# Two-layer HGRN2 and Conformer block with DeepNorm and squared-ReLU feed-forward

A Trainium2 kernel in Tile, and a series of changes to it. Each change is traced through the code, then its result is given.

The kernel processes 1024 tokens in two halves of 512. It first runs a gated recurrence over eight heads, then a feed-forward layer, a causal depthwise convolution mixer and a second feed-forward layer. Each projection is three fp32r matmuls on high and low parts, with weights streamed through the FIFO `Slots` objects `wa`, `wb` and `wv` in an order planned in advance. In the pool `mid` the list `steps` interleaves feed-forward chunks, pointwise products and `convolve` generators, which `Background.pump` advances one step at a time by a cost credit earned by matmul time. The residual tiles `y` and the convolution outputs `ct` share the two 16 KiB slots of `ypool`, and `kept` in DRAM holds the residual meanwhile. Tile dependencies and slot releases order the engines, and the tiles of a tag are first written in code order.

## The reference

~~~python
import jax, jax.numpy as jnp
from jax import lax
import numpy as np
D_MODEL = 1024
BATCH = 1
SEQ = 1024
DEPTH = 2
N_MIXERS = 2
N_A_LAYERS = (DEPTH + 1) // 2
N_B_LAYERS = DEPTH // 2
HGRN_EXPAND = 128
HGRN_HEADS = D_MODEL // HGRN_EXPAND
HGRN_HEAD_K = HGRN_EXPAND
HGRN_HEAD_V = D_MODEL // HGRN_HEADS
HGRN_CHUNK = 32
CONV_WIDTH = 31
D_FF = 4 * D_MODEL
DEEPNORM_ALPHA = (2.0 * DEPTH) ** 0.25
DEEPNORM_BETA = (8.0 * DEPTH) ** -0.25
LN_EPS = 1e-5
RMS_EPS = 1e-6
GATE_EPS = 1e-6
kernel_name = "hgrn2_conformer_interleaved_deepnorm"
def layer_norm(x, g, b):
    x32 = x.astype(jnp.float32)
    mu = jnp.mean(x32, axis=-1, keepdims=True)
    var = jnp.mean(jnp.square(x32 - mu), axis=-1, keepdims=True)
    y = (x32 - mu) * lax.rsqrt(var + LN_EPS) * g.astype(jnp.float32) + b.astype(jnp.float32)
    return y.astype(x.dtype)
def chunkwise_gated_recurrence(q, k, v, b):
    C = q.shape[-2]
    causal = jnp.tril(jnp.ones((C, C), dtype=bool))[:, :, None]
    def step(S, inp):
        qc, kc, vc, bc = inp
        diff = bc[..., :, None, :] - bc[..., None, :, :]
        decay = jnp.where(causal, jnp.exp(jnp.where(causal, diff, 0.0)), 0.0)
        scores = jnp.einsum('bhtd,bhsd,bhtsd->bhts', qc, kc, decay)
        o = (jnp.einsum('bhts,bhsv->bhtv', scores, vc)
             + jnp.einsum('bhtd,bhdv->bhtv', qc * jnp.exp(bc), S))
        b_last = bc[..., -1:, :]
        S = (jnp.exp(b_last)[..., 0, :, None] * S
             + jnp.einsum('bhsd,bhsv->bhdv', kc * jnp.exp(b_last - bc), vc))
        return S, o
    S0 = jnp.zeros(q.shape[1:3] + (q.shape[-1], v.shape[-1]), jnp.float32)
    _, o = lax.scan(step, S0, (q, k, v, b))
    return o
def hgrn2_mixer(h, w_in, lb, norm_g, w_out):
    B_, S_, D = h.shape
    H, dk, dv, C = HGRN_HEADS, HGRN_HEAD_K, HGRN_HEAD_V, HGRN_CHUNK
    nC = S_ // C
    proj = h @ w_in
    q, fz, v, g = jnp.split(proj, 4, axis=-1)
    q = jax.nn.silu(q.astype(jnp.float32))
    lb32 = lb.astype(jnp.float32)
    f = lb32 + (1.0 - lb32) * jax.nn.sigmoid(fz.astype(jnp.float32))
    log_f = jnp.log(jnp.maximum(f, GATE_EPS))
    k = 1.0 - f
    def to_chunks(t, d):
        return t.astype(jnp.float32).reshape(B_, nC, C, H, d).transpose(1, 0, 3, 2, 4)
    qc, kc, vc = to_chunks(q, dk), to_chunks(k, dk), to_chunks(v, dv)
    bc = jnp.cumsum(to_chunks(log_f, dk), axis=-2)
    o = chunkwise_gated_recurrence(qc, kc, vc, bc)
    o = o.transpose(1, 0, 3, 2, 4).reshape(B_, S_, H, dv)
    o = o * lax.rsqrt(jnp.mean(jnp.square(o), axis=-1, keepdims=True) + RMS_EPS)
    o = o * norm_g.astype(jnp.float32).reshape(H, dv)
    o = o.reshape(B_, S_, D) * jax.nn.silu(g.astype(jnp.float32))
    return o.astype(h.dtype) @ w_out
def conformer_conv_mixer(h, w_pw1, b_pw1, w_dw, b_dw, ln_g, ln_b, w_pw2, b_pw2):
    u = h @ w_pw1 + b_pw1
    a, gate = jnp.split(u, 2, axis=-1)
    u = a * jax.nn.sigmoid(gate)
    u = lax.conv_general_dilated(
        u, w_dw[:, None, :].astype(u.dtype), window_strides=(1,), padding=[(CONV_WIDTH - 1, 0)],
        dimension_numbers=('NWC', 'WIO', 'NWC'), feature_group_count=D_MODEL) + b_dw
    u = jax.nn.silu(layer_norm(u, ln_g, ln_b))
    return u @ w_pw2 + b_pw2
def setup_inputs(seed: int = 0) -> dict:
    key = jax.random.key(seed)
    ks = jax.random.split(key, 20)
    D, F, K = D_MODEL, D_FF, CONV_WIDTH
    beta = DEEPNORM_BETA
    def nrm(k, shape, scale):
        return jax.random.normal(k, shape, jnp.float32) * scale
    x = nrm(ks[0], (BATCH, SEQ, D), 1.0)
    ln_mix_g = 1.0 + nrm(ks[1], (DEPTH, D), 0.02)
    ln_mix_b = nrm(ks[2], (DEPTH, D), 0.02)
    ln_ffn_g = 1.0 + nrm(ks[3], (DEPTH, D), 0.02)
    ln_ffn_b = nrm(ks[4], (DEPTH, D), 0.02)
    ffn_w1 = nrm(ks[5], (DEPTH, D, F), D ** -0.5 * beta)
    ffn_w2 = nrm(ks[6], (DEPTH, F, D), F ** -0.5 * beta)
    col_scale = jnp.concatenate([jnp.ones((2 * D,), jnp.float32), jnp.full((D,), beta, jnp.float32),
                                 jnp.ones((D,), jnp.float32)])
    a_w_in = nrm(ks[7], (N_A_LAYERS, D, 4 * D), D ** -0.5) * col_scale
    a_lb_logits = nrm(ks[8], (N_A_LAYERS, D), 0.5)
    a_norm_g = 1.0 + nrm(ks[9], (N_A_LAYERS, D), 0.02)
    a_w_out = nrm(ks[10], (N_A_LAYERS, D, D), D ** -0.5 * beta)
    b_w_pw1 = nrm(ks[11], (N_B_LAYERS, D, 2 * D), D ** -0.5)
    b_b_pw1 = nrm(ks[12], (N_B_LAYERS, 2 * D), 0.02)
    b_w_dw = nrm(ks[13], (N_B_LAYERS, K, D), K ** -0.5)
    b_b_dw = nrm(ks[14], (N_B_LAYERS, D), 0.02)
    b_ln_g = 1.0 + nrm(ks[15], (N_B_LAYERS, D), 0.02)
    b_ln_b = nrm(ks[16], (N_B_LAYERS, D), 0.02)
    b_w_pw2 = nrm(ks[17], (N_B_LAYERS, D, D), D ** -0.5 * beta)
    b_b_pw2 = nrm(ks[18], (N_B_LAYERS, D), 0.02)
    return {"x": x, "ln_mix_g": ln_mix_g, "ln_mix_b": ln_mix_b, "ln_ffn_g": ln_ffn_g, "ln_ffn_b": ln_ffn_b,
            "ffn_w1": ffn_w1, "ffn_w2": ffn_w2,
            "a_w_in": a_w_in, "a_lb_logits": a_lb_logits, "a_norm_g": a_norm_g, "a_w_out": a_w_out,
            "b_w_pw1": b_w_pw1, "b_b_pw1": b_b_pw1, "b_w_dw": b_w_dw, "b_b_dw": b_b_dw,
            "b_ln_g": b_ln_g, "b_ln_b": b_ln_b, "b_w_pw2": b_w_pw2, "b_b_pw2": b_b_pw2}
def reference(x, ln_mix_g, ln_mix_b, ln_ffn_g, ln_ffn_b, ffn_w1, ffn_w2,
              a_w_in, a_lb_logits, a_norm_g, a_w_out,
              b_w_pw1, b_b_pw1, b_w_dw, b_b_dw, b_ln_g, b_ln_b, b_w_pw2, b_b_pw2):
    lb_soft = jax.nn.softmax(a_lb_logits.astype(jnp.float32), axis=0)
    lb_all = jnp.cumsum(lb_soft, axis=0) - lb_soft[0]
    for i in range(DEPTH):
        j = i // N_MIXERS
        if i % N_MIXERS == 0:
            mix = hgrn2_mixer(x, a_w_in[j], lb_all[j], a_norm_g[j], a_w_out[j])
        else:
            mix = conformer_conv_mixer(x, b_w_pw1[j], b_b_pw1[j], b_w_dw[j], b_b_dw[j],
                                       b_ln_g[j], b_ln_b[j], b_w_pw2[j], b_b_pw2[j])
        x = layer_norm(DEEPNORM_ALPHA * x + mix, ln_mix_g[i], ln_mix_b[i])
        ff = jnp.square(jax.nn.relu(x @ ffn_w1[i])) @ ffn_w2[i]
        x = layer_norm(DEEPNORM_ALPHA * x + ff, ln_ffn_g[i], ln_ffn_b[i])
    return x
_drawn_inputs = setup_inputs
def setup_inputs(seed=0):
    import zlib
    import numpy as np
    out = dict(_drawn_inputs(seed))
    spreads = {}
    factors = {'a_norm_g': 8.0,
     'b_b_pw1': 8.0,
     'b_b_dw': 7.133,
     'b_ln_g': 8.0,
     'b_ln_b': 8.0,
     'b_b_pw2': 4.16}
    for name, (base, spread) in spreads.items():
        noise = np.random.default_rng([zlib.crc32(name.encode()), seed]).standard_normal(out[name].shape)
        drawn = base * np.exp(spread * noise) if base else spread * noise
        out[name] = __import__('jax').numpy.asarray(drawn.astype(out[name].dtype))
    for name, factor in factors.items():
        out[name] = (out[name] * factor).astype(out[name].dtype)
    return out
~~~

## The kernel

This version passes the check below.

~~~python
from contextlib import ExitStack
import concourse.bass as bass
import concourse.tile as tile
from concourse import mybir
from concourse.masks import make_identity
F32 = mybir.dt.float32
F32R = mybir.dt.float32r
I32 = mybir.dt.int32
AF = mybir.ActivationFunctionType
ALU = mybir.AluOpType
PSUM = bass.MemoryType.PSUM
P = 128
D = 1024
S = 1024
KB = D // P
H = 8
HT = 512
NTB = HT // P
TAPS = 31
PAD = TAPS - 1
NFC = 8
ALPHA = 4.0 ** 0.25
LN_EPS = 1e-5
RMS_EPS = 1e-6
GATE_EPS = 1e-6
NG, LB, BPW1, BDW, CLG, CLB, TAP = 0, 8, 16, 32, 40, 48, 56
NPAR = TAP + KB * TAPS
SKEW0, SKEW1 = 4, 4
NPOOL = 11
RATES = {"P": 0.65, "U": 0.5, "D": 0.5}
SEQ = (
    "P00 P01 U04 P02 D04 P03 U05 P04 D05 P05 U06 D06 P06 U07 D07 R.2 P07 P10 P11 F0 P12 P13 P14 R.1 S0 R0 "
    "P15 UA0 P16 DA0 P17 UA1 DA1 UA2 F1 DA2 UA3 S1 DA3 UB0 DB0 UB1 DB1 UB2 DB2 UB3 DB3"
)
class Slots:
    def __init__(self, nc, pool, raw, tag, bufs):
        self.nc, self.pool, self.raw, self.tag, self.bufs = nc, pool, raw, tag, bufs
        self.queue, self.todo = [], []
    def plan(self, aps):
        self.todo.extend(aps)
    def load(self):
        nc = self.nc
        src = self.todo.pop(0)
        raw = self.raw.tile([P, 1024], F32, tag="raw", name="raw")
        nc.sync.dma_start(out=raw, in_=src)
        slot = self.pool.tile([P, 2, 1024], F32R, tag=self.tag, name=self.tag, bufs=self.bufs)
        nc.scalar.copy(out=slot[:, 0, :], in_=raw)
        nc.vector.tensor_tensor(out=slot[:, 1, :], in0=raw, in1=slot[:, 0, :].bitcast(F32), op=ALU.subtract)
        self.queue.append(slot)
    def ahead(self, n):
        while self.todo and len(self.queue) < n:
            self.load()
    def take(self, n=1):
        self.ahead(n)
        got, self.queue = self.queue[:n], self.queue[n:]
        return got
class Background:
    def __init__(self):
        self.jobs, self.rate, self.owed = [], 0.0, 0.0
    def pump(self, us):
        self.owed = min(self.owed + us * self.rate, 8.0)
        while self.jobs and self.owed > 0:
            self.step()
        if not self.jobs:
            self.owed = 0.0
    def step(self):
        try:
            self.owed -= next(self.jobs[0])
        except StopIteration:
            self.jobs.pop(0)
    def flush(self):
        while self.jobs:
            self.step()
        self.owed = 0.0
def body(ctx, tc, d, out):
    nc = tc.nc
    cst = ctx.enter_context(tc.tile_pool(name="cst", bufs=1))
    xpool = ctx.enter_context(tc.tile_pool(name="xpool", bufs=2))
    ypool = ctx.enter_context(tc.tile_pool(name="ypool", bufs=2))
    wpool = ctx.enter_context(tc.tile_pool(name="wpool", bufs=4))
    rpool = ctx.enter_context(tc.tile_pool(name="rpool", bufs=3))
    stat = ctx.enter_context(tc.tile_pool(name="stat", bufs=4))
    dram = ctx.enter_context(tc.tile_pool(name="dram", bufs=1, space=bass.MemoryType.DRAM))
    mm = ctx.enter_context(tc.tile_pool(name="mm", bufs=3, space=PSUM))
    wa = Slots(nc, wpool, rpool, "wa", 4)
    bg = Background()
    flip, more = [0], []
    def acc():
        flip[0] += 1
        if more and flip[0] % (3 + more[0][1]) >= 3:
            return more[0][0].tile([P, HT], F32, tag="mm2", name="acc2", bufs=more[0][1])
        return mm.tile([P, HT], F32, tag="mm", name="acc")
    def product(ps, parts):
        n = len(parts)
        for i, ((lh, ll), (rh, rl)) in enumerate(parts):
            nc.tensor.matmul(ps, lh, rh, start=i == 0, stop=False)
            nc.tensor.matmul(ps, lh, rl, start=False, stop=False)
            nc.tensor.matmul(ps, ll, rh, start=False, stop=i == n - 1)
        bg.pump(n * 3 * 0.216)
    def two(t, *rest):
        return t[(slice(None), 0) + rest], t[(slice(None), 1) + rest]
    def narrow(w, xt):
        return [(two(w, slice(k * P, (k + 1) * P)), two(xt, k)) for k in range(KB)]
    def wide(xt, t, ws):
        return [(two(xt, k, slice(t * P, (t + 1) * P)), two(ws[k // 2], slice((k % 2) * HT, (k % 2 + 1) * HT))) for k in range(KB)]
    def new_xT(name):
        return xpool.tile([P, 2, KB, HT], F32R, tag="xT", name=name)
    par = cst.tile([P, NPAR], F32, name="par")
    ident = cst.tile([P, P], F32, name="ident")
    def load_x(h):
        xt = new_xT(f"x0T{h}")
        for k in range(0, KB, 2):
            raw = rpool.tile([P, 1024], F32, tag="raw", name="rawx")
            nc.sync.dma_start(out=raw, in_=d["xT"][h, :, k : k + 2, :].rearrange("p k t -> p (k t)"))
            rv = raw.rearrange("p (k t) -> p k t", k=2)
            nc.scalar.copy(out=xt[:, 0, k : k + 2, :], in_=rv)
            nc.vector.tensor_tensor(out=xt[:, 1, k : k + 2, :], in0=rv, in1=xt[:, 0, k : k + 2, :].bitcast(F32), op=ALU.subtract)
        return xt
    for h in range(H):
        wa.plan([d["wqf"][h, 0], d["wqf"][h, 1]])
    wa.plan([d["wg"][0, i] for i in range(4)])
    wa.ahead(1)
    xT = [load_x(0)]
    wa.ahead(2)
    nc.gpsimd.dma_start(out=par, in_=d["par"])
    make_identity(nc, ident)
    nhalf = cst.tile([P, 8], F32, name="nhalf")
    nc.gpsimd.memset(nhalf, -0.5)
    one = cst.tile([P, 1], F32, name="one")
    nc.gpsimd.memset(one, 1.0)
    def power_m_half(dst, src, n):
        nc.gpsimd.tensor_tensor(out=dst, in0=src, in1=nhalf[:, :n], op=ALU.pow)
    lg = par[:, LB : LB + H]
    sm = cst.tile([P, 4, H], F32, name="sm")
    lb, oml = cst.tile([P, H], F32, name="lb"), cst.tile([P, H], F32, name="oml")
    nc.vector.tensor_tensor(out=sm[:, 0], in0=lg, in1=lg, op=ALU.subtract)
    nc.scalar.activation(sm[:, 1], sm[:, 0], AF.Exp)
    nc.vector.reciprocal(sm[:, 2], sm[:, 1])
    nc.vector.tensor_tensor(out=sm[:, 3], in0=sm[:, 1], in1=sm[:, 2], op=ALU.mult)
    nc.vector.tensor_tensor(out=lb, in0=sm[:, 3], in1=sm[:, 3], op=ALU.subtract)
    nc.vector.tensor_scalar(out=oml, in0=lb, scalar1=-1.0, scalar2=1.0, op0=ALU.mult, op1=ALU.add)
    y = [ypool.tile([P, NTB, D], F32, tag="y", name=f"o{h}") for h in range(2)]
    def gates(half, n, ws, pool, t0, t1):
        for t in range(NTB):
            ps = acc()
            product(ps, wide(xT[half], t, ws))
            ov = y[half][:, t, n * HT : (n + 1) * HT]
            sg = pool.tile([P, HT], F32, tag=t0, name="sg")
            nc.scalar.activation(sg, ps, AF.Sigmoid)
            nc.vector.tensor_tensor(out=sg, in0=ps, in1=sg, op=ALU.mult)
            sq = pool.tile([P, HT], F32, tag=t1, name="sq2")
            nc.scalar.activation(sq, ov, AF.Square)
            ss = stat.tile([P, 2, 4], F32, tag="ss", name="ss")
            nc.vector.tensor_reduce(out=ss[:, 0], in_=sq.rearrange("p (a b) -> p a b", a=4), op=ALU.add, axis=mybir.AxisListType.X)
            nc.gpsimd.tensor_scalar(out=ss[:, 1], in0=ss[:, 0], scalar1=1.0 / P, scalar2=RMS_EPS, op0=ALU.mult, op1=ALU.add)
            power_m_half(ss[:, 0], ss[:, 1], 4)
            for j in range(4):
                oj = ov[:, j * P : (j + 1) * P]
                nc.vector.scalar_tensor_tensor(
                    out=oj, in0=oj, scalar=ss[:, 0, j : j + 1], in1=sg[:, j * P : (j + 1) * P], op0=ALU.mult, op1=ALU.mult
                )
    with tc.tile_pool(name="p1", bufs=2, reuse_waits="tile") as p1, tc.tile_pool(
        name="ps1", bufs=1, space=PSUM, reuse_waits="tile"
    ) as ps1:
        wv = Slots(nc, p1, rpool, "wv", 2)
        wv.plan([d["wv"][p, i] for p in range(H // 2) for i in range(2)])
        wv.ahead(2)
        xT.append(load_x(1))
        mask = p1.tile([P, 3, P], F32, tag="mask", name="mask", bufs=1)
        nc.gpsimd.dma_start(out=mask, in_=d["mask"])
        qn = [p1.tile([P, HT], F32, tag=f"qn{i}", name=f"qn{i}", bufs=1) for i in range(2)]
        kn = [p1.tile([P, HT], F32, tag=f"kn{i}", name=f"kn{i}", bufs=1) for i in range(2)]
        at = [p1.tile([P, NTB, P], F32, tag=f"at{i}", name=f"at{i}", bufs=1) for i in range(2)]
        for t in qn + kn + at:
            nc.gpsimd.memset(t, 0.0)
        count = {"nk": 0, "at": 0}
        def lr(t, n):
            v = t.rearrange("p (b h n) -> p b h n", h=2, n=n)
            return v[:, :, 0, :], v[:, :, 1, :]
        def last(v, n):
            return v[:, :, n - 1 : n].to_broadcast([P, v.shape[1], n])
        def mul(o, a, b):
            nc.vector.tensor_tensor(out=o, in0=a, in1=b, op=ALU.mult)
        def recurrence(h, half, zq, zf, vt, state):
            sq = p1.tile([P, HT], F32, tag="sq", name="sq", bufs=1)
            nc.scalar.activation(sq, zq, AF.Sigmoid)
            q = p1.tile([P, HT], F32, tag="q", name="q")
            mul(q, zq, sq)
            k = p1.tile([P, HT], F32, tag="k", name="k")
            nc.scalar.activation(k, zf, AF.Sigmoid)
            nc.vector.tensor_scalar(out=k, in0=k, scalar1=oml[:, h : h + 1], scalar2=lb[:, h : h + 1], op0=ALU.mult, op1=ALU.add)
            F = p1.tile([P, HT], F32, tag="F", name="F")
            nc.vector.tensor_scalar(out=F, in0=k, scalar1=GATE_EPS, scalar2=None, op0=ALU.max)
            nc.scalar.activation(k, k, AF.Identity, bias=one, scale=-1.0)
            G = p1.tile([P, HT], F32, tag="G", name="G")
            (f_l, f_r), (g_l, g_r) = lr(F, 1), lr(G, 1)
            nc.scalar.copy(out=g_l, in_=f_r)
            nc.gpsimd.memset(g_r, 1.0)
            mul(f_r, f_r, f_l)
            def double(n):
                (f_l, f_r), (g_l, g_r) = lr(F, n), lr(G, n)
                mul(g_l, g_l, last(f_r, n))
                mul(f_r, f_r, last(f_l, n))
            double(2)
            (f_l, f_r), (g_l, g_r) = lr(F, 4), lr(G, 4)
            rc = p1.tile([P, HT], F32, tag="rc", name="rc", bufs=1)
            (r_l, r_r) = lr(rc, 4)
            nc.vector.reciprocal(r_l, g_l)
            nc.vector.reciprocal(r_r, f_r)
            qd = p1.tile([P, HT], F32, tag="qd", name="qd")
            kd = p1.tile([P, HT], F32, tag="kd", name="kd")
            (q_l, q_r), (k_l, k_r) = lr(q, 4), lr(k, 4)
            mul(lr(qd, 4)[0], q_l, r_l)
            mul(lr(qd, 4)[1], q_r, f_r)
            mul(lr(kd, 4)[0], k_l, g_l)
            mul(lr(kd, 4)[1], k_r, r_r)
            A = at[count["at"] % 2]
            count["at"] += 1
            pd = ps1.tile([P, NTB, P], F32, tag="pd", name="pd")
            for c in range(NTB):
                nc.tensor.matmul(pd[:, c, :], kd[:, c * P : (c + 1) * P], qd[:, c * P : (c + 1) * P], start=True, stop=True)
            def put(i, ps):
                nc.vector.copy_predicated(A, mask[:, i : i + 1, :].to_broadcast([P, NTB, P]).bitcast(I32), ps)
            put(0, pd)
            double(4)
            pc = None
            for n in (8, 16, 32, 64):
                i = count["nk"] % 2
                count["nk"] += 1
                mul(lr(qn[i], n)[1], lr(q, n)[1], lr(F, n)[1])
                mul(lr(kn[i], n)[0], lr(k, n)[0], lr(G, n)[0])
                if n == 8:
                    pe = ps1.tile([P, NTB, P], F32, tag="pe", name="pe")
                elif n == 16:
                    pc = ps1.tile([P, NTB, P], F32, tag="pc", name="pc")
                for c in range(NTB):
                    if n <= 16:
                        nc.tensor.matmul(
                            (pe if n == 8 else pc)[:, c, :], kn[i][:, c * P : (c + 1) * P], qn[i][:, c * P : (c + 1) * P], start=True, stop=True
                        )
                    else:
                        for s in range(0, P, 2 * n):
                            nc.tensor.matmul(
                                pc[s : s + n, c, s + n : s + 2 * n],
                                kn[i][:, c * P + s : c * P + s + n],
                                qn[i][:, c * P + s + n : c * P + s + 2 * n],
                                start=True,
                                stop=True,
                            )
                if n == 8:
                    put(1, pe)
                double(n)
            put(2, pc)
            mul(q, q, F)
            mul(k, k, G)
            dec = p1.tile([P, NTB], F32, tag="dec", name="dec")
            nc.scalar.copy(out=dec, in_=F.rearrange("p (c n) -> p c n", n=P)[:, :, P - 1])
            pk = ps1.tile([P, NTB, P], F32, tag="pd", name="pk")
            for c in range(NTB):
                nc.tensor.transpose(pk[:, c, :], k[:, c * P : (c + 1) * P], ident)
            kt = p1.tile([P, NTB, P], F32, tag="kt", name="kt")
            nc.scalar.copy(out=kt, in_=pk)
            po = ps1.tile([P, NTB, P], F32, tag="po", name="po")
            for c in range(NTB):
                vc = vt[:, half * NTB + c, (h % 2) * P : (h % 2 + 1) * P]
                if state is None:
                    nc.tensor.matmul(po[:, c, :], A[:, c, :], vc, start=True, stop=True)
                else:
                    nc.tensor.matmul(po[:, c, :], A[:, c, :], vc, start=True, stop=False)
                    nc.tensor.matmul(po[:, c, :], q[:, c * P : (c + 1) * P], state, start=False, stop=True)
                if half == 1 and c == NTB - 1:
                    break
                pst = ps1.tile([P, P], F32, tag="pst", name="pst")
                nc.tensor.matmul(pst, kt[:, c, :], vc, start=True, stop=True)
                new = p1.tile([P, P], F32, tag="state", name="state")
                if state is None:
                    nc.vector.tensor_copy(out=new, in_=pst)
                else:
                    nc.vector.scalar_tensor_tensor(out=new, in0=state, scalar=dec[:, c : c + 1], in1=pst, op0=ALU.mult, op1=ALU.add)
                state = new
            nc.scalar.copy(out=y[half][:, :, h * P : (h + 1) * P], in_=po)
            return state
        vts = {}
        def values(pair, tb):
            if tb == 0:
                vts[pair] = p1.tile([P, 2 * NTB, 2 * P], F32, tag="v", name="v"), wv.take(2)
            vt, ws = vts[pair]
            ps = acc()
            for j in range(2):
                half, t = divmod(tb + j, NTB)
                product(
                    ps[:, j * 256 : (j + 1) * 256],
                    [(two(xT[half], k, slice(t * P, (t + 1) * P)), two(ws[k // 4], slice((k % 4) * 256, (k % 4 + 1) * 256))) for k in range(KB)],
                )
            nc.scalar.copy(out=vt[:, tb : tb + 2, :], in_=ps.rearrange("p (a b) -> p a b", a=2))
            if tb == 2 * NTB - 2:
                wv.ahead(2)
        for pair in range(H // 2):
            for h in (2 * pair, 2 * pair + 1):
                wq, wf = wa.take(2)
                wa.ahead(2)
                state = None
                for half in range(2):
                    zs = []
                    for w in (wq, wf):
                        ps = acc()
                        product(ps, narrow(w, xT[half]))
                        zs.append(ps)
                    if h == half == 0:
                        for tb in range(0, 2 * NTB, 2):
                            values(0, tb)
                    state = recurrence(h, half, zs[0], zs[1], vts[pair][0], state)
                    if pair + 1 < H // 2:
                        values(pair + 1, 4 * (h % 2) + 2 * half)
        ws = wa.take(4)
        for half in range(2):
            gates(half, 0, ws, p1, "qd", "kd")
        wa.ahead(4)
    wbpool = ctx.enter_context(tc.tile_pool(name="wbpool", bufs=4, reuse_waits="tile"))
    gbpool = ctx.enter_context(tc.tile_pool(name="gbpool", bufs=1, reuse_waits="tile"))
    aux = ctx.enter_context(tc.tile_pool(name="aux", bufs=2, space=PSUM, reuse_waits="tile"))
    wb = Slots(nc, wbpool, rpool, "wb", 4)
    def split(hi, lo, ps, scale=None):
        if scale is None:
            nc.scalar.copy(out=hi, in_=ps)
            nc.vector.tensor_tensor(out=lo, in0=ps, in1=hi.bitcast(F32), op=ALU.subtract)
        else:
            nc.scalar.activation(hi, ps, AF.Copy, scale=scale)
            nc.vector.scalar_tensor_tensor(out=lo, in0=ps, scalar=scale, in1=hi.bitcast(F32), op0=ALU.mult, op1=ALU.subtract)
    def vec(src, tag):
        t = gbpool.tile([P, D], F32, tag=tag, name=tag)
        nc.sync.dma_start(out=t, in_=src.partition_broadcast(P))
        return t
    def rstd_of(yt):
        bs = stat.tile([P, 2, 6], F32, tag="bs", name="bs")
        for j in range(2):
            nc.vector.bn_stats(bs[:, j], yt[:, j * HT : (j + 1) * HT])
        mv = stat.tile([P, 4], F32, tag="mv", name="mv")
        nc.vector.bn_aggr(mv[:, 0:2], bs)
        nc.gpsimd.tensor_scalar(out=mv[:, 2:3], in0=mv[:, 1:2], scalar1=LN_EPS, scalar2=None, op0=ALU.add)
        power_m_half(mv[:, 3:4], mv[:, 2:3], 1)
        return mv[:, 0:1], mv[:, 3:4]
    def norm(yt, g, b):
        mu, rs = rstd_of(yt)
        nc.vector.scalar_tensor_tensor(out=yt, in0=yt, scalar=mu, in1=g, op0=ALU.subtract, op1=ALU.mult)
        nc.vector.scalar_tensor_tensor(out=yt, in0=yt, scalar=rs, in1=b, op0=ALU.mult, op1=ALU.add)
    def turn(yh, t, xt):
        for k in range(0, KB, 4):
            pt = aux.tile([P, 4, P], F32, tag="tp", name="pt")
            for j in range(4):
                nc.tensor.transpose(pt[:, j, :], yh[:, t, (k + j) * P : (k + j + 1) * P], ident)
            split(xt[:, 0, k : k + 4, t * P : (t + 1) * P], xt[:, 1, k : k + 4, t * P : (t + 1) * P], pt)
    wb.plan([d["wg"][1, i] for i in range(4)] + [d["wout"][1, i] for i in range(4)])
    wa.plan([d["wout"][0, i] for i in range(4)])
    def w1s(layer, c):
        return [d["w1"][layer, 4 * c + i] for i in range(4)]
    def w2s(layer, c):
        return [d["w2"][layer, c, n, kp] for n in range(2) for kp in range(2)]
    def pws(j):
        return [d["wpw1"][j, 1], d["wpw1"][j, 0]]
    for c in range(NFC - SKEW0):
        wa.plan(w1s(0, c))
        wb.plan(w2s(0, c))
    steps = [("A0", c) for c in range(NFC - SKEW0, NFC)]
    steps += [("R", float(w[1:])) if w[0] == "R" else (w[:-1], int(w[-1])) for w in SEQ.split()]
    for op, i in steps:
        if op == "A0":
            wa.plan(w1s(0, i))
            wb.plan(w2s(0, i))
        elif op == "U0":
            wa.plan(w1s(0, i))
        elif op == "D0":
            wb.plan(w2s(0, i))
        elif op in ("P0", "P1"):
            wa.plan(pws(i))
        elif op == "S":
            wa.plan([d["wpw2"][0, k] for k in range(4)])
            wb.plan([d["wpw2"][1, k] for k in range(4)])
        elif op in ("UA", "UB"):
            wa.plan(w1s(1, i))
        elif op in ("DA", "DB"):
            wb.plan(w2s(1, i))
    for c in range(SKEW1, NFC):
        wa.plan(w1s(1, c))
        wb.plan(w2s(1, c))
    oT = []
    wb.ahead(4)
    with tc.tile_pool(name="p2", bufs=2, reuse_waits="tile") as big, tc.tile_pool(name="mm2", bufs=3, space=PSUM, reuse_waits="tile") as mm2:
        more.append((mm2, 3))
        ws = wb.take(4)
        for half in range(2):
            ot = new_xT(f"oT{half}")
            gates(half, 1, ws, big, "sg", "sq2")
            for h in range(H):
                pt = aux.tile([P, HT], F32, tag="tp", name="pt")
                for t in range(NTB):
                    nc.tensor.transpose(pt[:, t * P : (t + 1) * P], y[half][:, t, h * P : (h + 1) * P], ident)
                split(ot[:, 0, h, :], ot[:, 1, h, :], pt, par[:, NG + h : NG + h + 1])
            oT.append(ot)
        wb.ahead(4)
        g, b = vec(d["ln_mix_g"][0], "g"), vec(d["ln_mix_b"][0], "b")
        y = [ypool.tile([P, NTB, D], F32, tag="y", name=f"y{h}") for h in range(2)]
        for half in range(2):
            nc.sync.dma_start(out=y[half], in_=d["x"][half * HT : (half + 1) * HT].rearrange("(t p) c -> p t c", p=P))
        x1T = []
        ws = [wa.take(4), wb.take(4)]
        for half in range(2):
            xt = new_xT(f"x1T{half}")
            for t in range(NTB):
                for n in range(2):
                    ps = acc()
                    product(ps, wide(oT[half], t, ws[n]))
                    yv = y[half][:, t, n * HT : (n + 1) * HT]
                    nc.vector.scalar_tensor_tensor(out=yv, in0=yv, scalar=ALPHA, in1=ps, op0=ALU.mult, op1=ALU.add)
                norm(y[half][:, t, :], g, b)
                turn(y[half], t, xt)
            x1T.append(xt)
        more.pop()
    def hidden(big, bufs):
        return [big.tile([P, 2, 2, HT], F32R, tag="h", name="h", bufs=bufs) for _ in range(2)]
    def up(big, hh, j, w1, xt):
        ps = acc()
        product(ps, narrow(w1, xt))
        r = big.tile([P, HT], F32, tag="r", name="r")
        nc.scalar.activation(r, ps, AF.Relu)
        hi, lo = two(hh[j // 2], j % 2)
        nc.scalar.activation(hi, r, AF.Square)
        nc.scalar.activation(r, r, AF.Square)
        nc.vector.tensor_tensor(out=lo, in0=r, in1=hi.bitcast(F32), op=ALU.subtract)
    def down(yh, hh, w2, first, after=None):
        for t in range(NTB):
            for n in range(2):
                ps = acc()
                product(
                    ps,
                    [
                        (two(hh[k // 2], k % 2, slice(t * P, (t + 1) * P)), two(w2[2 * n + k // 2], slice((k % 2) * HT, (k % 2 + 1) * HT)))
                        for k in range(4)
                    ],
                )
                yv = yh[:, t, n * HT : (n + 1) * HT]
                if first:
                    nc.vector.scalar_tensor_tensor(out=yv, in0=yv, scalar=ALPHA, in1=ps, op0=ALU.mult, op1=ALU.add)
                else:
                    nc.vector.tensor_tensor(out=yv, in0=yv, in1=ps, op=ALU.add)
            if after:
                after(t)
    def chunk_both(big, xT, first, after=None):
        wb.ahead(4)
        hs = [hidden(big, 4) for _ in range(2)]
        if first:
            w1 = wa.take(4)
            for half in range(2):
                for j in range(4):
                    up(big, hs[half], j, w1[j], xT[half])
            wa.ahead(3)
        else:
            for j in range(4):
                (w1,) = wa.take(1)
                for half in range(2):
                    up(big, hs[half], j, w1, xT[half])
                wa.ahead(3)
        w2 = wb.take(4)
        for half in range(2):
            down(y[half], hs[half], w2, first, after and (lambda t, half=half: after(half, t)))
    def chunk_up(big, xt):
        wb.ahead(4)
        hh = hidden(big, 2)
        for j in range(4):
            (w1,) = wa.take(1)
            up(big, hh, j, w1, xt)
            wa.ahead(3)
        return hh
    def chunk_down(hh, half, first, after=None):
        down(y[half], hh, wb.take(4), first, after)
        wb.ahead(4)
    g, b = vec(d["ln_ffn_g"][0], "g"), vec(d["ln_ffn_b"][0], "b")
    with tc.tile_pool(name="p4", bufs=3, reuse_waits="tile") as big, tc.tile_pool(name="mm4", bufs=3, space=PSUM, reuse_waits="tile") as mm4:
        more.append((mm4, 3))
        for c in range(NFC - SKEW0):
            chunk_both(big, x1T, c == 0)
        more.pop()
    x2T, sT, x3T = [None, None], [None, None], [None, None]
    ct = [None, None]
    kept = [dram.tile([NTB, P, D], F32, name=f"kept{h}") for h in range(2)]
    with tc.tile_pool(name="mid", bufs=2, reuse_waits="tile") as big, tc.tile_pool(name="mmid", bufs=1, space=PSUM, reuse_waits="tile") as mmid:
        more.append((mmid, 1))
        halo = big.tile([P, KB, PAD], F32, tag="halo", name="halo", bufs=1)
        def pointwise(half, j):
            wG, wA = wa.take(2)
            pg, pa = acc(), acc()
            product(pg, narrow(wG, x2T[half]))
            product(pa, narrow(wA, x2T[half]))
            wa.ahead(3)
            sg = big.tile([P, HT], F32, tag="r", name="sg")
            nc.scalar.activation(sg, pg, AF.Sigmoid, bias=par[:, BPW1 + KB + j : BPW1 + KB + j + 1])
            u = big.tile([P, PAD + HT], F32, tag="u", name="u", bufs=6)
            if half == 0:
                nc.gpsimd.memset(u[:, :PAD], 0.0)
            else:
                nc.scalar.copy(out=u[:, :PAD], in_=halo[:, j, :])
            nc.vector.scalar_tensor_tensor(out=u[:, PAD:], in0=pa, scalar=par[:, BPW1 + j : BPW1 + j + 1], in1=sg, op0=ALU.add, op1=ALU.mult)
            if half == 0:
                nc.scalar.copy(out=halo[:, j, :], in_=u[:, HT:])
            if j == 0:
                ct[half] = ypool.tile([P, NTB, D], F32, tag="y", name=f"ct{half}")
            bg.jobs.append(convolve(half, j, u))
        def convolve(half, j, u):
            def tap(i):
                return par[:, TAP + j * TAPS + i : TAP + j * TAPS + i + 1]
            def sh(i):
                return u[:, i : i + HT]
            ca = [mmid.tile([P, HT], F32, tag=f"cv{i}", name=f"cv{i}") for i in range(2)]
            nd = TAPS - NPOOL
            nc.vector.tensor_scalar(out=ca[0], in0=sh(0), scalar1=tap(0), scalar2=par[:, BDW + j : BDW + j + 1], op0=ALU.mult, op1=ALU.add)
            yield 0.6
            nc.vector.tensor_scalar(out=ca[1], in0=sh(1), scalar1=tap(1), scalar2=None, op0=ALU.mult)
            yield 0.6
            cb = None
            k = nd
            for i in range(2, nd):
                if k < TAPS and (k - nd) * (nd - 2) <= (i - 2) * NPOOL:
                    if cb is None:
                        cb = big.tile([P, HT], F32, tag="cb", name="cb", bufs=1)
                        nc.scalar.activation(cb, sh(k), AF.Copy, scale=tap(k))
                    else:
                        tp = big.tile([P, HT], F32, tag="prod", name="prod")
                        nc.scalar.activation(tp, sh(k), AF.Copy, scale=tap(k))
                        nc.gpsimd.tensor_tensor(out=cb, in0=cb, in1=tp, op=ALU.add)
                    k += 1
                a = ca[i % 2]
                nc.vector.scalar_tensor_tensor(out=a, in0=sh(i), scalar=tap(i), in1=a, op0=ALU.mult, op1=ALU.add)
                yield 0.6
            assert k == TAPS
            cc = cb
            nc.vector.tensor_tensor(out=cc, in0=ca[0], in1=cb, op=ALU.add)
            yield 0.6
            nc.vector.tensor_tensor(out=cc, in0=ca[1], in1=cc, op=ALU.add)
            yield 0.6
            pt = aux.tile([P, NTB, P], F32, tag="tp", name="pt")
            for t in range(NTB):
                nc.tensor.transpose(pt[:, t, :], cc[:, t * P : (t + 1) * P], ident)
            nc.scalar.copy(out=ct[half][:, :, j * P : (j + 1) * P], in_=pt)
            yield 0.0
        def finish(half):
            bg.flush()
            for t in range(NTB):
                mu, rs = rstd_of(ct[half][:, t, :])
                nc.vector.tensor_scalar(out=ct[half][:, t, :], in0=ct[half][:, t, :], scalar1=mu, scalar2=rs, op0=ALU.subtract, op1=ALU.mult)
            st = new_xT(f"sT{half}")
            for j in range(KB):
                pt = aux.tile([P, HT], F32, tag="tp", name="pt")
                for t in range(NTB):
                    nc.tensor.transpose(pt[:, t * P : (t + 1) * P], ct[half][:, t, j * P : (j + 1) * P], ident)
                z = big.tile([P, HT], F32, tag="prod", name="z")
                sg = big.tile([P, HT], F32, tag="r", name="sg")
                gj, bj = par[:, CLG + j : CLG + j + 1], par[:, CLB + j : CLB + j + 1]
                nc.scalar.activation(z, pt, AF.Identity, bias=bj, scale=gj)
                nc.scalar.activation(sg, pt, AF.Sigmoid, bias=bj, scale=gj)
                nc.vector.tensor_tensor(out=z, in0=z, in1=sg, op=ALU.mult)
                split(st[:, 0, j, :], st[:, 1, j, :], z)
            sT[half] = st
            y[half] = ypool.tile([P, NTB, D], F32, tag="y", name=f"y2{half}")
            for t in range(NTB):
                nc.sync.dma_start(out=y[half][:, t, :], in_=kept[half][t])
        def ended(half):
            def after(t):
                if t == 0:
                    x2T[half] = new_xT(f"x2T{half}")
                norm(y[half][:, t, :], g, b)
                turn(y[half], t, x2T[half])
                nc.sync.dma_start(out=kept[half][t], in_=y[half][:, t, :])
            return after
        def second(half):
            w = [wa.take(4), wb.take(4)]
            for t in range(NTB):
                for n in range(2):
                    yv = y[half][:, t, n * HT : (n + 1) * HT]
                    nc.vector.scalar_tensor_tensor(out=yv, in0=yv, scalar=ALPHA, in1=bp2[:, n * HT : (n + 1) * HT], op0=ALU.mult, op1=ALU.add)
            xt = new_xT(f"x3T{half}")
            g, b = vec(d["ln_mix_g"][1], "g"), vec(d["ln_mix_b"][1], "b")
            order = [(t, n) for n in range(2) for t in range(NTB)] if half == 0 else [(t, n) for t in range(NTB) for n in range(2)]
            for t, n in order:
                ps = acc()
                product(ps, wide(sT[half], t, w[n]))
                yv = y[half][:, t, n * HT : (n + 1) * HT]
                nc.vector.tensor_tensor(out=yv, in0=yv, in1=ps, op=ALU.add)
                if n == 1:
                    norm(y[half][:, t, :], g, b)
                    turn(y[half], t, xt)
                elif half == 0 and t == NTB - 1:
                    wa.ahead(3)
            wa.ahead(3)
            wb.ahead(4)
            x3T[half] = xt
        hh, fixed = None, 0.0
        for op, i in steps:
            if op == "R":
                fixed = i
            bg.rate = fixed or RATES.get(op[0], 0.0)
            if op == "A0":
                hh = chunk_up(big, x1T[0])
                chunk_down(hh, 0, False, ended(0) if i == NFC - 1 else None)
            elif op == "U0":
                hh = chunk_up(big, x1T[1])
            elif op == "D0":
                chunk_down(hh, 1, False, ended(1) if i == NFC - 1 else None)
            elif op in ("P0", "P1"):
                pointwise(int(op[1]), i)
            elif op == "F":
                finish(i)
                bp2 = vec(d["b_pw2"], "g")
            elif op == "S":
                second(i)
            elif op in ("UA", "UB"):
                hh = chunk_up(big, x3T["AB".index(op[1])])
            elif op in ("DA", "DB"):
                chunk_down(hh, "AB".index(op[1]), i == 0)
        bg.flush()
        more.pop()
    g, b = vec(d["ln_ffn_g"][1], "g"), vec(d["ln_ffn_b"][1], "b")
    def last_norm(half, t):
        norm(y[half][:, t, :], g, b)
        r0 = half * HT + t * P
        nc.sync.dma_start(out=out[r0 : r0 + P, :], in_=y[half][:, t, :])
    with tc.tile_pool(name="p7", bufs=3, reuse_waits="tile") as big, tc.tile_pool(name="mm7", bufs=3, space=PSUM, reuse_waits="tile") as mm7:
        more.append((mm7, 3))
        for c in range(SKEW1, NFC):
            chunk_both(big, x3T, False, last_norm if c == NFC - 1 else None)
        more.pop()
def _layout(inputs):
    import numpy as np
    i = {k: np.asarray(v) for k, v in inputs.items()}
    c = np.ascontiguousarray
    x = i["x"][0]
    r = {"x": c(x), "xT": c(x.reshape(2, HT, KB, P).transpose(0, 3, 2, 1))}
    w = i["a_w_in"][0]
    def cols(m, n):
        return m.reshape(KB, P, n, P).transpose(2, 1, 0, 3)
    def wide(m):
        return m.reshape(4, 2, P, 2, HT).transpose(3, 0, 2, 1, 4)
    r["wqf"] = c(np.stack([cols(w[:, :D], H), cols(w[:, D : 2 * D], H)], 1)).reshape(H, 2, P, 1024)
    r["wv"] = c(w[:, 2 * D : 3 * D].reshape(2, 4, P, 4, 256).transpose(3, 0, 2, 1, 4)).reshape(4, 2, P, 1024)
    r["wg"] = c(wide(w[:, 3 * D :])).reshape(2, 4, P, 1024)
    r["wout"] = c(wide(i["a_w_out"][0])).reshape(2, 4, P, 1024)
    r["wpw2"] = c(wide(i["b_w_pw2"][0])).reshape(2, 4, P, 1024)
    p = i["b_w_pw1"][0]
    r["wpw1"] = c(np.stack([cols(p[:, :D], KB), cols(p[:, D:], KB)], 1)).reshape(KB, 2, P, 1024)
    r["w1"] = c(np.stack([cols(i["ffn_w1"][j], 32) for j in range(2)])).reshape(2, 32, P, 1024)
    r["w2"] = c(i["ffn_w2"].reshape(2, NFC, 2, 2, P, 2, HT).transpose(0, 1, 5, 2, 4, 3, 6)).reshape(2, NFC, 2, 2, P, 1024)
    def chan(v):
        return v.reshape(-1, P).T
    r["par"] = c(
        np.concatenate(
            [chan(i[n][0]) for n in ("a_norm_g", "a_lb_logits", "b_b_pw1", "b_b_dw", "b_ln_g", "b_ln_b")]
            + [i["b_w_dw"][0].reshape(TAPS, KB, P).transpose(2, 1, 0).reshape(P, KB * TAPS)],
            1,
        )
    )
    s, t = np.arange(P)[:, None], np.arange(P)[None, :]
    m = np.zeros((P, 3, P), np.float32)
    m[:, 0] = (s // 8 == t // 8) & (s <= t)
    m[:, 1] = (s // 16 == t // 16) & (s // 8 < t // 8)
    m[:, 2] = s // 16 < t // 16
    r["mask"] = m
    for n in ("ln_mix_g", "ln_mix_b", "ln_ffn_g", "ln_ffn_b"):
        r[n] = c(i[n])
    r["b_pw2"] = c(i["b_b_pw2"][0])
    return r
def kernel(**inputs):
    import concourse.bacc as _bacc
    from concourse.bass_utils import run_bass_kernel_spmd as _run
    nc = _bacc.Bacc("TRN2", target_bir_lowering=False, num_devices=1, dynamic_dma_scratch_size=1024)
    arrays, aps = {}, {}
    for name, a in _layout(inputs).items():
        arrays[f"in_{name}_dram"] = a
        aps[name] = nc.dram_tensor(f"in_{name}_dram", a.shape, mybir.dt.from_np(a.dtype), kind="ExternalInput").ap()
    out = nc.dram_tensor("out_0_dram", (S, D), F32, kind="ExternalOutput").ap()
    with tile.TileContext(nc) as tc, ExitStack() as ctx:
        body(ctx, tc, aps, out)
    r = _run(nc, [arrays], core_ids=[0])
    return r.results[0]["out_0_dram"].reshape(1, S, D)
~~~

## The check

Each version is built for the chip and then run in the instruction-level simulator with its race detector on. The run must end, and the outputs must be finite and agree with the reference within bounds. A version can fail by a data race (a PSUM bank conflict among them), a semaphore race, a deadlock, NaN or inf, wrong values, a read of memory that it has not written, or a refusal by the build. The simulator fills memory that was never written with NaN and refuses most reads of bytes that still belong to an earlier tile. Tile gives a tile its slot at its first write; tiles of one tag take their slots in the order in which the code first writes them, while other ready work may be reordered; a deadlock over slots is found when the kernel is built.

## Change 1, to the kernel above

~~~diff
--- before.py
+++ after.py
@@ -29,7 +29,7 @@
 NPOOL = 11
 RATES = {"P": 0.65, "U": 0.5, "D": 0.5}
 SEQ = (
-    "P00 P01 U04 P02 D04 P03 U05 P04 D05 P05 U06 D06 P06 U07 D07 R.2 P07 P10 P11 F0 P12 P13 P14 R.1 S0 R0 "
+    "U04 P00 P01 P02 D04 P03 U05 P04 D05 P05 U06 D06 P06 U07 D07 R.2 P07 P10 P11 F0 P12 P13 P14 R.1 S0 R0 "
     "P15 UA0 P16 DA0 P17 UA1 DA1 UA2 F1 DA2 UA3 S1 DA3 UB0 DB0 UB1 DB1 UB2 DB2 UB3 DB3"
 )
 class Slots:
@@ -68,8 +68,8 @@
             self.owed -= next(self.jobs[0])
         except StopIteration:
             self.jobs.pop(0)
-    def flush(self):
-        while self.jobs:
+    def flush(self, job):
+        while job in self.jobs:
             self.step()
         self.owed = 0.0
 def body(ctx, tc, d, out):
@@ -312,14 +312,17 @@
                     state = recurrence(h, half, zs[0], zs[1], vts[pair][0], state)
                     if pair + 1 < H // 2:
                         values(pair + 1, 4 * (h % 2) + 2 * half)
-        ws = wa.take(4)
-        for half in range(2):
-            gates(half, 0, ws, p1, "qd", "kd")
-        wa.ahead(4)
     wbpool = ctx.enter_context(tc.tile_pool(name="wbpool", bufs=4, reuse_waits="tile"))
     gbpool = ctx.enter_context(tc.tile_pool(name="gbpool", bufs=1, reuse_waits="tile"))
     aux = ctx.enter_context(tc.tile_pool(name="aux", bufs=2, space=PSUM, reuse_waits="tile"))
     wb = Slots(nc, wbpool, rpool, "wb", 4)
+    flip = [0]
+    more = []
+    def acc():
+        flip[0] += 1
+        if more and flip[0] % (3 + more[0][1]) >= 3:
+            return more[0][0].tile([P, HT], F32, tag="mm2", name="acc2", bufs=more[0][1])
+        return mm.tile([P, HT], F32, tag="mm", name="acc")
     def split(hi, lo, ps, scale=None):
         if scale is None:
             nc.scalar.copy(out=hi, in_=ps)
@@ -481,7 +484,7 @@
             chunk_both(big, x1T, c == 0)
         more.pop()
     x2T, sT, x3T = [None, None], [None, None], [None, None]
-    ct = [None, None]
+    ct, conv = [None, None], [None, None]
     kept = [dram.tile([NTB, P, D], F32, name=f"kept{h}") for h in range(2)]
     with tc.tile_pool(name="mid", bufs=2, reuse_waits="tile") as big, tc.tile_pool(name="mmid", bufs=1, space=PSUM, reuse_waits="tile") as mmid:
         more.append((mmid, 1))
@@ -504,7 +507,8 @@
                 nc.scalar.copy(out=halo[:, j, :], in_=u[:, HT:])
             if j == 0:
                 ct[half] = ypool.tile([P, NTB, D], F32, tag="y", name=f"ct{half}")
-            bg.jobs.append(convolve(half, j, u))
+            conv[half] = convolve(half, j, u)
+            bg.jobs.append(conv[half])
         def convolve(half, j, u):
             def tap(i):
                 return par[:, TAP + j * TAPS + i : TAP + j * TAPS + i + 1]
@@ -543,7 +547,7 @@
             nc.scalar.copy(out=ct[half][:, :, j * P : (j + 1) * P], in_=pt)
             yield 0.0
         def finish(half):
-            bg.flush()
+            bg.flush(conv[half])
             for t in range(NTB):
                 mu, rs = rstd_of(ct[half][:, t, :])
                 nc.vector.tensor_scalar(out=ct[half][:, t, :], in0=ct[half][:, t, :], scalar1=mu, scalar2=rs, op0=ALU.subtract, op1=ALU.mult)
@@ -616,7 +620,6 @@
                 hh = chunk_up(big, x3T["AB".index(op[1])])
             elif op in ("DA", "DB"):
                 chunk_down(hh, "AB".index(op[1]), i == 0)
-        bg.flush()
         more.pop()
     g, b = vec(d["ln_ffn_g"][1], "g"), vec(d["ln_ffn_b"][1], "b")
     def last_norm(half, t):
~~~

The change removes the `gates` calls for columns 0 to 511 and their `wa.take(4)`, redefines `acc`, moves `U04` ahead of `P00`, and makes `finish` flush only up to its half's last convolution. Two things are to be checked: whether all columns of `y` are gated before `oT` is built and `wa.take` stays in step with its plan, and whether `ct[1]` and `y[0]` get `ypool` slots in an order that can proceed.

The remaining call `gates(half, 1, ws, big, "sg", "sq2")` covers `n * HT : (n + 1) * HT`, which is columns 512 to 1023. No line now normalises or gates columns 0 to 511, yet the transposes into `ot` read all eight heads. Heads 0 to 3 enter the output projection as recurrence output scaled by the `a_norm_g` columns of `par` alone.

The plan `wa.plan([d["wg"][0, i] for i in range(4)])` is still there, and `take` serves a FIFO. At `ws = [wa.take(4), wb.take(4)]` the first four tiles are therefore `wg[0]` instead of `wout[0]`. Every later `wa.take` stays four tiles behind: `w1 = wa.take(4)` gets `wout[0]`. All of these tiles are `[P, 2, 1024]`, so nothing refuses them.

`conv[0]` ends as the job of `P07`, so `F0` finishes the first half and leaves `P10` and `P11` queued. The reload of `y[0]` takes the slot that `y[1]` left after `D07`. `ct[1]` takes that of `ct[0]` after the transposes in `finish(0)`. This order proceeds, and the run ends with wrong outputs.

Verdict: it gives wrong values.

Result: the version gave wrong values.

~~~text
output 0 (1, 1024, 1024): relative error 1.311e+00 (under 2e-2 is asked for); farthest at (0, 73, 185): -6.109266757965088 for 0.9789481163024902
~~~

## Change 2, to the kernel above

~~~diff
--- before.py
+++ after.py
@@ -29,7 +29,7 @@
 NPOOL = 11
 RATES = {"P": 0.65, "U": 0.5, "D": 0.5}
 SEQ = (
-    "P00 P01 U04 P02 D04 P03 U05 P04 D05 P05 U06 D06 P06 U07 D07 R.2 P07 P10 P11 F0 P12 P13 P14 R.1 S0 R0 "
+    "U04 P00 P01 P02 D04 P03 U05 P04 D05 P05 U06 D06 P06 U07 D07 R.2 P07 P10 P11 F0 P12 P13 P14 R.1 S0 R0 "
     "P15 UA0 P16 DA0 P17 UA1 DA1 UA2 F1 DA2 UA3 S1 DA3 UB0 DB0 UB1 DB1 UB2 DB2 UB3 DB3"
 )
 class Slots:
@@ -68,8 +68,8 @@
             self.owed -= next(self.jobs[0])
         except StopIteration:
             self.jobs.pop(0)
-    def flush(self):
-        while self.jobs:
+    def flush(self, job):
+        while job in self.jobs:
             self.step()
         self.owed = 0.0
 def body(ctx, tc, d, out):
@@ -402,6 +402,8 @@
         y = [ypool.tile([P, NTB, D], F32, tag="y", name=f"y{h}") for h in range(2)]
         for half in range(2):
             nc.sync.dma_start(out=y[half], in_=d["x"][half * HT : (half + 1) * HT].rearrange("(t p) c -> p t c", p=P))
+        wa.plan([d["w1"][0, i] for i in range(4 * (NFC - SKEW0))])
+        wb.plan([d["w2"][0, c, n, kp] for c in range(NFC - SKEW0) for n in range(2) for kp in range(2)])
         x1T = []
         ws = [wa.take(4), wb.take(4)]
         for half in range(2):
@@ -448,18 +450,11 @@
     def chunk_both(big, xT, first, after=None):
         wb.ahead(4)
         hs = [hidden(big, 4) for _ in range(2)]
-        if first:
-            w1 = wa.take(4)
+        for j in range(4):
+            (w1,) = wa.take(1)
             for half in range(2):
-                for j in range(4):
-                    up(big, hs[half], j, w1[j], xT[half])
+                up(big, hs[half], j, w1, xT[half])
             wa.ahead(3)
-        else:
-            for j in range(4):
-                (w1,) = wa.take(1)
-                for half in range(2):
-                    up(big, hs[half], j, w1, xT[half])
-                wa.ahead(3)
         w2 = wb.take(4)
         for half in range(2):
             down(y[half], hs[half], w2, first, after and (lambda t, half=half: after(half, t)))
@@ -481,7 +476,7 @@
             chunk_both(big, x1T, c == 0)
         more.pop()
     x2T, sT, x3T = [None, None], [None, None], [None, None]
-    ct = [None, None]
+    ct, conv = [None, None], [None, None]
     kept = [dram.tile([NTB, P, D], F32, name=f"kept{h}") for h in range(2)]
     with tc.tile_pool(name="mid", bufs=2, reuse_waits="tile") as big, tc.tile_pool(name="mmid", bufs=1, space=PSUM, reuse_waits="tile") as mmid:
         more.append((mmid, 1))
@@ -504,7 +499,8 @@
                 nc.scalar.copy(out=halo[:, j, :], in_=u[:, HT:])
             if j == 0:
                 ct[half] = ypool.tile([P, NTB, D], F32, tag="y", name=f"ct{half}")
-            bg.jobs.append(convolve(half, j, u))
+            conv[half] = convolve(half, j, u)
+            bg.jobs.append(conv[half])
         def convolve(half, j, u):
             def tap(i):
                 return par[:, TAP + j * TAPS + i : TAP + j * TAPS + i + 1]
@@ -543,7 +539,7 @@
             nc.scalar.copy(out=ct[half][:, :, j * P : (j + 1) * P], in_=pt)
             yield 0.0
         def finish(half):
-            bg.flush()
+            bg.flush(conv[half])
             for t in range(NTB):
                 mu, rs = rstd_of(ct[half][:, t, :])
                 nc.vector.tensor_scalar(out=ct[half][:, t, :], in0=ct[half][:, t, :], scalar1=mu, scalar2=rs, op0=ALU.subtract, op1=ALU.mult)
@@ -616,7 +612,6 @@
                 hh = chunk_up(big, x3T["AB".index(op[1])])
             elif op in ("DA", "DB"):
                 chunk_down(hh, "AB".index(op[1]), i == 0)
-        bg.flush()
         more.pop()
     g, b = vec(d["ln_ffn_g"][1], "g"), vec(d["ln_ffn_b"][1], "b")
     def last_norm(half, t):
~~~

The change moves `U04` ahead of `P00`, limits each flush to one half's convolutions, plans the early `w1` and `w2` loads once more, and gives `chunk_both` one loop order. Two things are to be checked: whether `wa.take` and `wb.take` still return the weights their callers expect, and whether convolutions left queued after `finish(0)` can get their `u` and `ypool` slots without a deadlock.

`plan` extends `todo` at its end and `load` pops from its front. The 16 repeated `w1` pieces and 16 repeated `w2` pieces stand behind every piece already planned, so each `take` gets its old piece. In the last `chunk_both`, `wa.ahead(3)` loads three extra `w1` pieces that nobody reads, while `wb` loads none. Chunk 0 still takes four `w1` pieces, in the order `j`, and feeds each to both halves. `U04` moves in plan and execution alike, since both walk `steps`.

A convolution costs 22 x 0.6 = 13.2. `F0` runs through the job of `P07`; `P10` and `P11` stay queued. `P12` to `P14` earn 6.2 and `S0` 4.1, so five `u` tiles are live of six. The first product of `P15` adds 3.4 and retires `P10` before a new `u` is written; `UA0` and `DA0` retire one each before `P16` and `P17`.

The reload of `y[0]` takes the slot of the old `y[1]`, stored to `kept` at `D07`. `ct[1]` takes that of `ct[0]` after its transposes. `F1` flushes the last jobs and reloads `y[1]` into the slot of `ct[1]`.

Verdict: it passes the check.

Result: the version passed the check.

## Change 3, to the kernel above

~~~diff
--- before.py
+++ after.py
@@ -29,7 +29,7 @@
 NPOOL = 11
 RATES = {"P": 0.65, "U": 0.5, "D": 0.5}
 SEQ = (
-    "P00 P01 U04 P02 D04 P03 U05 P04 D05 P05 U06 D06 P06 U07 D07 R.2 P07 P10 P11 F0 P12 P13 P14 R.1 S0 R0 "
+    "U04 P00 P01 P02 D04 P03 U05 P04 D05 P05 U06 D06 P06 U07 D07 R.2 P07 P10 P11 F0 P12 P13 P14 R.1 S0 R0 "
     "P15 UA0 P16 DA0 P17 UA1 DA1 UA2 F1 DA2 UA3 S1 DA3 UB0 DB0 UB1 DB1 UB2 DB2 UB3 DB3"
 )
 class Slots:
@@ -68,8 +68,8 @@
             self.owed -= next(self.jobs[0])
         except StopIteration:
             self.jobs.pop(0)
-    def flush(self):
-        while self.jobs:
+    def flush(self, job):
+        while job in self.jobs:
             self.step()
         self.owed = 0.0
 def body(ctx, tc, d, out):
@@ -481,7 +481,7 @@
             chunk_both(big, x1T, c == 0)
         more.pop()
     x2T, sT, x3T = [None, None], [None, None], [None, None]
-    ct = [None, None]
+    ct, conv = [None, None], [None, None]
     kept = [dram.tile([NTB, P, D], F32, name=f"kept{h}") for h in range(2)]
     with tc.tile_pool(name="mid", bufs=2, reuse_waits="tile") as big, tc.tile_pool(name="mmid", bufs=1, space=PSUM, reuse_waits="tile") as mmid:
         more.append((mmid, 1))
@@ -543,7 +543,7 @@
             nc.scalar.copy(out=ct[half][:, :, j * P : (j + 1) * P], in_=pt)
             yield 0.0
         def finish(half):
-            bg.flush()
+            bg.flush(conv[half])
             for t in range(NTB):
                 mu, rs = rstd_of(ct[half][:, t, :])
                 nc.vector.tensor_scalar(out=ct[half][:, t, :], in0=ct[half][:, t, :], scalar1=mu, scalar2=rs, op0=ALU.subtract, op1=ALU.mult)
@@ -616,7 +616,6 @@
                 hh = chunk_up(big, x3T["AB".index(op[1])])
             elif op in ("DA", "DB"):
                 chunk_down(hh, "AB".index(op[1]), i == 0)
-        bg.flush()
         more.pop()
     g, b = vec(d["ln_ffn_g"][1], "g"), vec(d["ln_ffn_b"][1], "b")
     def last_norm(half, t):
~~~

The change moves `U04` ahead of `P00`, makes `finish` call `bg.flush(conv[half])`, and drops the closing flush. Two things are to be checked: whether every convolution has run before `finish` reads its `ct` tile and the pool `mid` closes, and whether the second-half convolutions still queued after `finish(0)` can get their `u` and `ypool` slots in the new order of first writes.

`conv` stays `[None, None]`, because `bg.jobs.append(convolve(half, j, u))` stores nothing in it. `None in self.jobs` is false, so both flushes run no step. `finish(0)` thus reads columns of `ct[0]` that the job of `P07` writes later, a fault that a run would show. The build meets another first.

The nine jobs of `P07` and `P10` to `P17` cost 9 x 13.2 = 118.8. From `P10` to `UA3` the pumps earn 4.1 + 6.2 + 4.1 + 20.2 + 72.6 = 107.3, and `S1` has rate 0. The last job, `P17`, therefore issues its transposes and its copy into `ct[1]` after `S1` in the code. The six `u` slots suffice.

At `F1` the two `ypool` slots hold `ct[1]` and the reloaded `y[0]`, which is used to the end. The reload of `y[1]` waits for `ct[1]`, and `ct[1]` waits for the copy of `P17`. That copy's `pt` comes after the eight `tp` tiles of `turn` in `S1`, and those transpose `y[1]`. The circle is closed, and `bp2` and the accumulators of `S1` stay held behind it.

Verdict: it deadlocks.

Result: the version deadlocked.

~~~text
DeadlockException: Deadlock detected!
Tile g_13094 (needed by I-13095, InstDMACopy from kernel.py::332) is waiting for a slot of tag 'g' (without tag= or offset=, a tile's tag is its name) of pool 'gbpool' (bufs=1); all of that tag's slots are held by g_12707.
Tile b_14719 (needed by I-14720, InstDMACopy from kernel.py::332) is waiting for a slot of tag 'b' (without tag= or offset=, a tile's tag is its name) of pool 'gbpool' (bufs=1); all of that tag's slots are held by b_13096.
Tile y21_12702 (needed by I-12703, InstDMACopy from kernel.py::565) is waiting for a slot of tag 'y' of pool 'ypool' (bufs=2); all of that tag's slots are held by ct1_10539, y20_10743.
[cut]
~~~
